# Six-layer transformer forward pass with mixed attention variants and two MLP layers

A Trainium2 kernel in raw Bass, and a series of changes to it. Each change is traced through the code, then its result is given.

The kernel keeps the activations `X` in SBUF and applies six layers in turn: four attention layers of different kinds and two squared-ReLU MLPs, each behind an RMS norm. Operands of most matmuls are split into a high and a low float32r part, and products of these parts accumulate in eight PSUM banks. Most attention runs as a software pipeline in `run_units`: at each step, older units pass through their later stages (transpose, copy, value product) before newer units get their scores and exponentials. Each engine has a `Queue` whose operations are recorded in program order; a counted `do` adds one to the engine's semaphore and returns a token that other operations wait on. `Ring` and `Slot` objects hand out buffers and carry in `free` the token that the next writer must wait for, and `alias` lays the buffers of different layers over the same SBUF bytes.

## The inputs

The reference program's inputs, by name, type and shape:

~~~text
x: float32 [1, 512, 1024]
l0_norm: float32 [1024]
l0_w_in: float32 [1024, 4096]
l0_w_out: float32 [1024, 1024]
l1_norm: float32 [1024]
l1_w_in: float32 [1024, 1472]
l1_q_a_norm: float32 [256]
l1_w_uq: float32 [256, 1536]
l1_kv_a_norm: float32 [128]
l1_w_ukv: float32 [128, 2048]
l1_q_head_norm: float32 [192]
l1_k_head_norm: float32 [192]
l1_w_out: float32 [1024, 1024]
l2_norm: float32 [1024]
l2_w_in: float32 [1024, 2560]
l2_q_head_norm: float32 [64]
l2_k_head_norm: float32 [64]
l2_sinks: float32 [16]
l2_w_out: float32 [1024, 1024]
l3_norm: float32 [1024]
l3_w_in: float32 [1024, 4096]
l3_w_out: float32 [1024, 1024]
mix_norm_g_2: float32 [2, 1024]
mlp_norm_g_2: float32 [2, 1024]
even_w_in_2: float32 [1, 1024, 2268]
even_cmp_pe_2: float32 [1, 2, 32, 64]
even_cmp_w1_2: float32 [1, 2, 2048, 256]
even_cmp_w2_2: float32 [1, 2, 256, 64]
even_w_out_2: float32 [1, 1024, 1024]
odd_w_in_2: float32 [1, 1024, 3072]
odd_lambda_2: float32 [1, 4, 64]
odd_subln_g_2: float32 [1, 128]
odd_w_out_2: float32 [1, 1024, 1024]
mlp_w_up_2: float32 [2, 1024, 4096]
mlp_w_down_2: float32 [2, 4096, 1024]
final_norm_g_2: float32 [1024]
~~~

## The kernel

This version passes the check below. Parts that the changes do not touch are left out, as marked.

~~~python
import math
from contextlib import ExitStack
import numpy as np
import concourse.bass as bass
from concourse import mybir
F32 = mybir.dt.float32
FR = mybir.dt.float32r
BF16 = mybir.dt.bfloat16
ALU = mybir.AluOpType
ACT = mybir.ActivationFunctionType
AX = mybir.AxisListType
T = 512
NT = 4
DM = 1024
KT = 8
EPS = 1e-6
NEG = -1e30
TAKEN = -3e38
BW = 1024
NR, NS = 2, 3
LAMBDA_INIT = 0.8 - 0.6 * math.exp(-0.3)
F32_MAX = float(np.finfo(np.float32).max)
SQ_MAX = float(np.float32(1.8446743e19))
SUM_MAX = F32_MAX * 2.0 ** -16
CONST = {"ident": 0, "ones": 128, "ntri": 256, "nones": 384, "rot": 512, "mnat": 640, "mstick": 768,
         "cmask": 896, "cos_a": 1920, "sin_a": 2432, "cos_b": 2944, "sin_b": 3456}
CONST_W = 3968
GAIN = {}
GAIN_W = 0
# ... lines 30 to 34 left out
class Queue:
    def __init__(self, sem):
        self.sem, self.n, self.ops, self.seen = sem, 0, [], {}
# ... lines 38 to 48 left out
    def do(self, fn, *toks, inc=True):
        self.wait(*toks)
        if not inc:
            self.ops.append(fn)
            return None
        self.n += 1
        self.ops.append(lambda e, s=self.sem: fn(e).then_inc(s, 1))
        return (self.sem, self.n)
    def play(self, eng):
        for op in self.ops:
            op(eng)
class Slot:
    def __init__(self, ap):
        self.ap, self.free = ap, None
class Ring:
    def __init__(self, slots):
        self.slots, self.i = slots, 0
    def next(self):
        s = self.slots[self.i % len(self.slots)]
        self.i += 1
        return s
def program(nc, A, out, start=0, stop=99):
    ctx = ExitStack()
    with ctx:
        def sb(name, shape, dt=F32):
            return ctx.enter_context(nc.sbuf_tensor(name, shape, dt))
        def sem(name):
            return ctx.enter_context(nc.semaphore(name))
        PE, DV, AC, GP = (Queue(sem(n)) for n in ("s_pe", "s_dve", "s_act", "s_pool"))
        SP = Queue(None)
        X = sb("X", [128, KT, T])
        HH = sb("HH", [128, KT, T], FR)
        HL = sb("HL", [128, KT, T], FR)
        WRAW = [sb(f"WRAW{i}", [128, BW]) for i in range(NR)]
        WH = [sb(f"WH{i}", [128, BW], FR) for i in range(NS)]
        WL = [sb(f"WL{i}", [128, BW], FR) for i in range(NS)]
        def alias(specs):
            with ExitStack() as c:
                return [c.enter_context(nc.sbuf_tensor(n, s, d)) for n, s, d in specs]
        mqlh, mqll, mklh, mkll = alias([("mqlh", [128, 2, T], FR), ("mqll", [128, 2, T], FR),
                                        ("mklh", [128, 1, T], FR), ("mkll", [128, 1, T], FR)])
        SCR = sb("SCR", [128, 3 * 1280])
        ST = sb("ST", [128, 512])
        CF = sb("CF", [128, 640])
        CM = sb("CM", [128, 128])
        CB = sb("CB", [128, 128 * 3 + 1024], BF16)
        ROPE = sb("ROPE", [128, 2, T])
        GC = sb("GC", [128, GAIN_W])
        RS = sb("RS", [128, T])
        TMP = sb("TMP", [128, 4, T])
        EPSC = sb("EPSC", [128, 5])
        ACC = sb("ACC", [128, T])
        EHH, EHL = sb("EHH", [128, 2, 62], FR), sb("EHL", [128, 2, 62], FR)
        MORE = sb("MORE", [128, 2 * T])
        RN = sb("RN", [128, NT])
        l0q, l0k, l0v, l0g = alias([(n, [128, KT, T], F32) for n in ("l0q", "l0k")] +
                                   [("l0v", [128, NT, DM], F32), ("l0g", [128, KT, T], F32)])
        (mlg, mqn, mqr, mkn, mkr, mv) = alias([
            ("mlg", [128, KT, T], F32), ("mqn", [128, 8, T], F32), ("mqr", [128, 4, T], F32),
            ("mkn", [128, 8, T], F32), ("mkr", [128, 4, T], F32), ("mv", [128, NT, DM], F32)])
        mkpe, mksq = MORE[:, 0:T], MORE[:, T:2 * T]
        (eqa, eka, eqi, eki, eqb, eks, ekw, ekc, evc, enat, ebh, ebl, evh, evl, ekcT, evbd, esel, esc) = alias([
            ("eqa", [128, 4, T], F32), ("eka", [128, 2, T], FR), ("eqi", [128, 2, T], F32), ("eki", [128, T], F32),
            ("eqb", [128, 4, T], F32), ("eks", [128, 4, T], FR), ("ekw", [128, 4, T], FR),
            ("ekc", [128, 2, T], F32), ("evc", [128, 2, T], F32), ("enat", [128, NT, 348], F32),
            ("ebh", [128, 16, 62], FR), ("ebl", [128, 16, 62], FR),
            ("evh", [128, 16, 62], FR), ("evl", [128, 16, 62], FR), ("ekcT", [128, 2, 62], F32), ("evbd", [128, 2, 2, 128], F32),
            ("esel", [128, 3, T], BF16), ("esc", [128, 1152], F32)])
        EQ = alias([("under", [128, 25 * T + NT * 348], F32), ("EQ", [128, 7, T], FR)])[1]
        more = [Slot(MORE[:, 512 * i:512 * i + 512]) for i in range(2)]
        esum = MORE[0:62, 512:1024].rearrange("p (w n) -> p w n", w=2)
        EPC = MORE[:, 0:512].rearrange("p (i n) -> p i n", i=2)
        oq, ok, ov = alias([("oq", [128, KT, T], F32), ("ok", [128, KT, T], F32), ("ov", [128, NT, DM], F32)])
        HIDH0, HIDL0, HIDH1, HIDL1 = alias([(f"HID{i}", [128, KT, T], FR) for i in range(4)])
        BANK = [Slot(ctx.enter_context(nc.psum_tensor(f"BANK{i}", [128, T], F32))) for i in range(8)]
        banks = Ring(BANK)
        s_c, s_cf, s_cb, s_rope = (sem(n) for n in ("s_c", "s_cf", "s_cb", "s_rope"))
        s_x = [sem(f"s_x{i}") for i in range(4)]
        s_w = [sem(f"s_w{i}") for i in range(3)]
        s_out = [sem(f"s_out{k}") for k in range(KT)]
        ident, ones, ntri, nones, rot = (CF[:, 128 * i:128 * i + 128] for i in range(5))
        identb, mnat, mstick = (CB[:, 128 * i:128 * i + 128] for i in range(3))
        PCT = ekc[:, :, :]
        cmask = CB[:, 384:384 + 1024].rearrange("p (i h n) -> p i h n", i=NT, h=8)
        stat_at = [0]
        def stats(n):
            a = stat_at[0]
            if a + n > 512:
                a = 0
            stat_at[0] = a + n
            return ST[:, a:a + n]
        def gain(name):
            a, n = GAIN[name]
            return GC[:, a:a + n]
# ... lines 143 to 153 left out
        def constants():
            SP.do(lambda e: e.dma_start(CF[:, :], cst[:, 0:640]).then_inc(s_cf, 16), inc=False)
            SP.do(lambda e: e.dma_start(ROPE[:, :, :].rearrange("p k t -> p (k t)"),
                                        cst[:, 1920:2944]).then_inc(s_rope, 16), inc=False)
            SP.do(lambda e: e.dma_start(SCR[:, 0:1280], cst[:, 640:1920]).then_inc(s_cb, 16), inc=False)
        def bf16_constants():
            t = DV.do(lambda e: e.tensor_copy(CB[:, 0:128], CF[:, 0:128]), (s_cf, 16))
            t = DV.do(lambda e: e.tensor_copy(CB[:, 128:128 * 3 + 1024], SCR[:, 0:1280]), (s_cb, 16))
            t = DV.do(lambda e: e.tensor_copy(CM[:, :], SCR[:, 0:128]))
            for q in (PE, AC, GP, DV):
                q.wait(t, (s_rope, 16))
        def ln_exp():
            AC.do(lambda e: e.preload_act_table_set("natural_log_exp_and_others"), inc=False)
# ... lines 167 to 171 left out
        ready = {}
        at = {"load": 0, "split": 0, "use": 0}
        def load_next():
            b = at["load"]
            if b >= len(stream):
                return
            at["load"] += 1
# ... lines 179 to 196 left out
        def take(kt, cols):
            b = at["use"]
            at["use"] += 1
            assert stream[b][2] == kt * cols, (b, stream[b], kt, cols)
            h = WH[b % NS][:, 0:kt * cols].rearrange("p (k n) -> p k n", k=kt)
            lo = WL[b % NS][:, 0:kt * cols].rearrange("p (k n) -> p k n", k=kt)
            return b, h, lo
        def release(b, tok):
            split_free[b % NS] = tok
            split_next()
# ... lines 207 to 209 left out
        def products(dst, sets, toks, first=True, last=True):
# ... lines 211 to 215 left out
            return tok
        def three(ah, al, bh, bl, ks, oks):
            sets = []
            for k in ks:
                sets += [(ah(k), bh(k), oks[k]), (al(k), bh(k), None), (ah(k), bl(k), None)]
            return sets
# ... lines 222 to 251 left out
        rs = Slot(RS[:, :])
        def split(dh, dl, src, tok, *free):
            th = AC.do(lambda e: e.activation(dh, src, ACT.Copy), tok, *free)
            tl = DV.do(lambda e: e.tensor_tensor(dl, src, dh.bitcast(F32), ALU.subtract), th, tok, *free)
            return [th, tl]
        def split_sb(dh, dl, src, tok, *free):
            th = AC.do(lambda e: e.activation(dh, src, ACT.Copy), tok, *free)
            tl = GP.do(lambda e: e.tensor_tensor(dl, src, dh.bitcast(F32), ALU.subtract), th, tok, *free)
            return [th, tl]
        def inv_rms(dst, bank, width, tok, *free):
            a = AC.do(lambda e: e.activation(dst, bank, ACT.Ln, bias=epsc, scale=1.0 / width), tok, *free)
            b = AC.do(lambda e: e.activation(dst, dst, ACT.Exp, scale=-0.5), a)
            return a, b
        def sum_squares(srcs, toks, rows=128):
            bank = banks.next()
            for i, (src, p0) in enumerate(srcs):
# ... lines 268 to 289 left out
        def h_hi(k):
            return HH[:, k, :]
        def h_lo(k):
            return HL[:, k, :]
        after_tile = []
        def hook():
            now = after_tile[:]
            after_tile.clear()
            for f in now:
                f()
        def norm_h(g, x_ok, h_free):
            h_ok, acc = [], ACC[:, :]
            t = None
            for k in range(KT):
                ok = x_ok[k]
                th = AC.do(lambda e, k=k: e.activation(HH[:, k, :], X[:, k, :], ACT.Copy, scale=g[:, k:k + 1]),
                           ok, h_free)
                tl = DV.do(lambda e, k=k: e.scalar_tensor_tensor(
                    out=HL[:, k, :], in0=X[:, k, :], scalar=g[:, k:k + 1], in1=HH[:, k, :].bitcast(F32),
                    op0=ALU.mult, op1=ALU.subtract), th, ok, h_free)
                h_ok.append([th, tl])
                if k == 0:
                    t = AC.do(lambda e: e.activation(acc, X[:, 0, :], ACT.Square), ok, acc_free[0])
                else:
                    s = tmps.next()
                    tq = AC.do(lambda e, k=k, s=s: e.activation(s.ap, X[:, k, :], ACT.Square), ok, s.free)
                    t = DV.do(lambda e, s=s: e.tensor_tensor(acc, acc, s.ap, ALU.add), t, tq)
                    s.free = t
            def factor():
                bank = banks.next()
                tok = PE.do(lambda e: e.matmul(bank.ap[:, :], ones, acc, start=True, stop=True), t, bank.free, (s_cf, 16))
                acc_free[0] = tok
                s = tmps.next()
                t0 = DV.do(lambda e: e.tensor_scalar(s.ap, bank.ap[:, :], 1.0 / DM, EPS, ALU.mult, ALU.add), tok, s.free)
                a, r = inv_rms(rs.ap, bank.ap[:, :], DM, tok, rs.free, (DV.sem, DV.n))
                bank.free = [a, t0]
                t1 = DV.do(lambda e: e.tensor_tensor(s.ap, s.ap, rs.ap, ALU.mult), t0, r)
                t1 = DV.do(lambda e: e.tensor_tensor(s.ap, s.ap, rs.ap, ALU.mult), t1)
                t1 = DV.do(lambda e: e.tensor_scalar(s.ap, s.ap, -0.5, 1.5, ALU.mult, ALU.add), t1)
                r = DV.do(lambda e: e.tensor_tensor(rs.ap, rs.ap, s.ap, ALU.mult), t1)
                s.free = r
                r_ok[0] = r
                bank2 = banks.next()
                for i in range(NT):
                    tok = PE.do(lambda e, i=i: e.matmul(
                        bank2.ap[:, i:i + 1], RS[0:1, 128 * i:128 * i + 128], ones[0:1, 0:1], start=True, stop=True,
                        skip_group_check=True), r, bank2.free, inc=(i == NT - 1))
                bank2.free = rn_ok[0] = DV.do(lambda e: e.tensor_copy(RN[:, :], bank2.ap[:, 0:NT]), tok)
            after_tile.append(factor)
            return h_ok
        acc_free, r_ok, rn_ok = [None], [None], [None]
        def by_rs(dst, bank, tok, *free):
            return DV.do(lambda e: e.tensor_tensor(dst, bank, RS[0:bank.shape[0], 0:bank.shape[1]], ALU.mult),
                         tok, r_ok[0], *free)
        def by_rn(dst, bank, i, tok, *free):
            return DV.do(lambda e: e.tensor_scalar(dst, bank, RN[:, i:i + 1], None, ALU.mult), tok, rn_ok[0], *free)
        def add_x(m):
            def evac(_, bank, tok):
                t = DV.do(lambda e: e.tensor_tensor(X[:, m, :], X[:, m, :], bank[:, :], ALU.add), tok, x_tok[m])
                x_tok[m] = t
                return t
            return evac
        x_tok = [None] * KT
        def out_proj(h_ok):
            lin_t(KT, KT, h_hi, h_lo, h_ok, lambda m, bank, tok: add_x(m)(m, bank, tok))
            return list(x_tok)
        scr_slots = [Slot(SCR[:, 512 * i:512 * i + 512]) for i in range(7)]
        e_ring = Ring(scr_slots[0:6])
        p_ring = Ring(scr_slots[6:7] + more)
        sc_ring = Ring(BANK[0:4])
        tr_ring = Ring(BANK[4:6])
        o_ring = Ring(BANK[6:8])
        class Unit:
            def __init__(self, n, i, scale=1.0, out=None, rows=None, ok=None, pairs=(), bias=(), v=None, gate=None,
                         gate_ok=None, before=None, close=None, first=True, copy_on=0, a=None, b=None, prep=None,
                         after=None):
                self.n, self.i, self.scale, self.out, self.rows, self.ok = n, i, scale, out, rows, ok
                self.pairs, self.bias, self.v, self.gate, self.gate_ok = pairs, bias, v, gate, gate_ok
                self.before, self.close, self.first, self.copy_on, self.a, self.b = before, close, first, copy_on, a, b
                self.prep, self.after = prep, after
        def u_scores(u):
            u.sc = sc_ring.next()
            sets = [(a, b, slice(0, u.n)) for a, b in u.pairs] + [(identb, b, c) for c, b in u.bias]
            for i, (a, b, c) in enumerate(sets):
                tok = PE.do(lambda e, a=a, b=b, c=c, i=i: e.matmul(
                    u.sc.ap[:, c], a, b, start=(i == 0), stop=(i == len(sets) - 1), skip_group_check=True),
                    u.ok if i == 0 else None, u.sc.free if i == 0 else None, inc=(i == len(sets) - 1))
            u.t = tok
            if u.after:
                u.after(tok)
            if u.prep:
                u.prep()
        halves = (slice(0, 64), slice(64, 128))
        def split_head(b, s, x, src, oks, tok, *free, eng=GP):
            p, o = halves[b], halves[1 - b]
            th = AC.do(lambda e: e.activation(s[p, :], src[p, :], ACT.Copy), tok, *free)
            oks += [th, eng.do(lambda e: e.tensor_tensor(s[o, :], src[p, :], s[p, :].bitcast(F32), ALU.subtract),
                               th, tok, *free)]
            if x is not None:
                oks.append(DV.do(lambda e: e.tensor_tensor(x[p, :], src[p, :], s[p, :].bitcast(F32), ALU.subtract),
                                 th, tok, *free))
                oks.append(AC.do(lambda e: e.activation(x[o, :], src[p, :], ACT.Copy), tok, *free))
        def split_shared(s, x, src, tok, *free):
            p, o = halves
            ta = AC.do(lambda e: e.activation(s[p, :], src[p, :], ACT.Copy), tok, *free)
            tb = AC.do(lambda e: e.activation(x[o, :], src[o, :], ACT.Copy), tok, *free)
            tc = DV.do(lambda e: e.tensor_tensor(x[p, :], src[p, :], s[p, :].bitcast(F32), ALU.subtract), ta, tok, *free)
            td = DV.do(lambda e: e.tensor_tensor(s[o, :], src[o, :], x[o, :].bitcast(F32), ALU.subtract), tb, tok, *free)
            return [ta, tb, tc, td]
        def u_max(u):
            st = stats(4)
            m, nm, sm, r = (st[:, i:i + 1] for i in range(4))
            src = u.sc.ap[:, 0:u.n]
            tm = DV.do(lambda e: e.tensor_reduce(m, src, AX.X, ALU.max), u.t)
            tm = DV.do(lambda e: e.tensor_scalar(nm, m, -u.scale, None, ALU.mult), tm)
            u.e = e_ring.next()
            u.ex, u.r, u.sm = u.e.ap[:, 0:u.n], r, sm
            u.te = AC.do(lambda e: e.activation(u.ex, src, ACT.Exp, bias=nm, scale=u.scale, accum_out=sm), tm, u.e.free)
            u.sc.free = u.te
        def u_recip(u):
            u.tr = DV.do(lambda e: e.reciprocal(u.r, u.sm), u.te)
        def u_scale(u):
            u_recip(u)
            g = 1.0 if u.gate is None else u.gate
            u.tp = GP.do(lambda e: e.tensor_scalar(u.ex, u.ex, u.r, g, ALU.mult, ALU.mult), u.tr, u.gate_ok)
        def u_turn(u):
            u.tr_b = tr_ring.next()
            nb = u.n // 128
            for j in range(nb):
                c = slice(128 * j, 128 * j + 128)
                tok = PE.do(lambda e, c=c: e.transpose(u.tr_b.ap[:, c], u.ex[:, c], ident), u.tp,
                            u.tr_b.free, inc=(j == nb - 1))
            u.e.free = tok
            u.tt = tok
        def u_copy(u):
            u.p = p_ring.next()
            dst, src = u.p.ap[:, 0:u.n], u.tr_b.ap[:, 0:u.n]
            if u.copy_on == 0:
                tc = DV.do(lambda e: e.tensor_copy(dst, src), u.tt, u.p.free)
            else:
                tc = AC.do(lambda e: e.activation(dst, src, ACT.Copy), u.tt, u.p.free)
            u.tr_b.free = tc
            u.tc = tc
        def u_values(u):
            if u.before is not None:
                u.before(u)
            o = u.out
            dst = o.bank.ap[u.rows, 128 * u.i:128 * u.i + 128]
            nb = u.n // 128
            for j in range(nb):
                c = slice(128 * j, 128 * j + 128)
                tok = PE.do(lambda e, j=j, c=c: e.matmul(dst, u.v(j), u.p.ap[:, c], start=(j == 0 and u.first),
                                                         stop=(j == nb - 1), skip_group_check=True),
                            u.tc, inc=(j == nb - 1))
            u.p.free = tok
            if u.close is not None:
                u.close(u, tok)
        def run_units(units, stages=None, each=None):
            stages = stages or [(0, u_scores), (1, u_max), (3, u_scale), (5, u_turn), (6, u_copy), (7, u_values)]
            last = max(lag for lag, _ in stages)
            for step in range(len(units) + last):
                for lag, f in reversed(stages):
                    if 0 <= step - lag < len(units):
                        f(units[step - lag])
                if each:
                    each()
        def schedule(units, fills, ahead):
            for at, fill in fills:
                if at < ahead:
                    fill()
                else:
                    units[at - ahead].prep = fill
        class Out:
            def __init__(self):
                self.bank = None
        def take_bank(u):
            u.out.bank = o_ring.next()
            PE.wait(u.out.bank.free)
# ... lines 468 to 481 left out
        def stick_layer():
# ... lines 483 to 486 left out
            for dst, scale in ((l0q, 0.125), (l0k, 1.0)):
                def evac(m, bank, tok, dst=dst, scale=scale):
                    t = DV.do(lambda e: e.scalar_tensor_tensor(
                        out=dst[:, m, :], in0=bank[:, :], scalar=scale, in1=RS[:, :],
                        op0=ALU.mult, op1=ALU.mult), tok, r_ok[0])
                    qk_ok.append(t)
                    return t
# ... lines 494 to 496 left out
                def evac(i, bank, tok, b=b):
                    t = by_rn(l0v[:, i, 256 * b:256 * b + 256], bank[:, 0:256], i, tok)
                    qk_ok.append(t)
                    return t
                lin_n(256, h_hi, h_lo, h_ok, evac)
            g_ok = []
            def evac(m, bank, tok):
                t = by_rs(l0g[:, m, :], bank[:, :], tok)
                g_ok.append(AC.do(lambda e: e.activation(l0g[:, m, :], l0g[:, m, :], ACT.Silu), t))
                return t
# ... lines 507 to 595 left out
        def mla_layer(x_ok):
# ... lines 597 to 600 left out
            def evac(m, bank, tok):
                lat[m] = by_rs(raw[m], bank[:, :], tok, before)
                return lat[m]
# ... lines 604 to 606 left out
            def evac_g(m, bank, tok):
                t = by_rs(mlg[:, m, :], bank[:, :], tok, before)
                silu_due.append((m, t))
                if steps:
                    steps.pop(0)()
                return t
# ... lines 613 to 631 left out
            def key_rope():
                kpe["sq"] = AC.do(lambda e: e.activation(mksq[:, :], mkpe[:, :], ACT.Square), lat[3])
                t = DV.do(lambda e: e.tensor_scalar(mkpe[:, :], mkpe[:, :], gain("kr"), None, ALU.mult), kpe["sq"])
                rope(mkpe[:, :], mkpe[:, :], t, lambda t: kpe.update(ok=t))
# ... lines 636 to 638 left out
            up_ok = {"q": [], "k": [], "v": []}
            def into(dst, key):
                def f(m, bank, tok):
                    t = DV.do(lambda e: e.tensor_copy(dst(m), bank[:, :]), tok, lat_done, before)
                    up_ok[key].append(t)
                    return t
                return f
# ... lines 646 to 733 left out
        def even_layer(x_ok):
# ... lines 735 to 740 left out
            ok_ = {}
            def roped(dsts, key):
                def f(m, bank, tok):
                    s = tmps.next()
                    t = by_rs(s.ap, bank[:, :], tok, s.free)
                    def done(r):
                        s.free = r
                        ok_.setdefault(key, []).append(r)
# ... lines 749 to 751 left out
            tiles = ([("s", "ka", (eka, 0)), ("r", "qi", lambda: eki[:, :])] +
# ... lines 753 to 757 left out
                     [("s", "kw", (ekw, k)) for k in range(2)])
            def shifted(dst, k, src, tok, key):
                ta = AC.do(lambda e: e.activation(dst[0:64, k, :], src[0:64, :], ACT.Copy), tok, before)
                tb = DV.do(lambda e: e.tensor_copy(dst[64:128, k, 0:T - 1], src[64:128, 1:T]), tok, before)
                ok_.setdefault(key, []).append([ta, tb])
                return [ta, tb]
# ... lines 764 to 792 left out
                def one():
                    m8 = stats(8)
                    t = DV.do(lambda e: e.max(m8, acc), st[0])
                    st[0] = DV.do(lambda e: e.match_replace(acc, m8, acc, TAKEN), t)
                def done():
                    sel_ok[i] = DV.do(lambda e: e.tensor_scalar(esel[:, i - 1, 0:n], acc, TAKEN, NEG,
                                                                ALU.not_equal, ALU.mult), st[0])
                rounds.extend([one] * 16 + [done])
            def tick(n=1):
                for _ in range(n):
                    if rounds:
                        rounds.pop(0)()
# ... lines 805 to 825 left out
            def project_n(c0, w):
                def evac(i, bank, tok):
                    t = by_rn(enat[:, i, c0:c0 + w], bank[:, 0:w], i, tok, before)
                    n_ok.append(t)
                    return t
                lin_n(256, h_hi, h_lo, h_ok, evac)
            def windows(which, src, key):
                raw = SCR[:, 1024 * which:1024 * which + 992].rearrange("p (l n) -> p l n", l=16)
                for g in range(2):
# ... lines 835 to 886 left out
            def weights(i):
# ... lines 888 to 891 left out
                E = s.ap[:, 0:256].rearrange("p (h n) -> p h n", h=8)
                for b in range(2):
                    p = slice(64 * b, 64 * b + 64)
                    bank = banks.next()
                    S = bank.ap[:, 0:128].rearrange("p (h n) -> p h n", h=4)
# ... lines 897 to 910 left out
                def rest():
# ... lines 912 to 918 left out
                    def turn():
                        for g in range(2):
                            tb_ = banks.next()
                            tok = PE.do(lambda e, g=g, tb_=tb_: e.transpose(
                                tb_.ap[:, 0:128], s.ap[:, 128 * g:128 * g + 128], ident), u, tb_.free)
                            tc = AC.do(lambda e, g=g, tb_=tb_: e.activation(PCT[:, g, c], tb_.ap[:, 0:128], ACT.Copy),
                                       tok)
                            tb_.free = tc
# ... lines 927 to 934 left out
            index_ok = list(n_ok)
            low_on[0] = GP
            for i in range(1, NT):
                score(i)
# ... lines 939 to 944 left out
            for b in range(9, 20):
                tick(3 if b < 16 else 1)
                project(b)
                if b < 17:
# ... lines 949 to 960 left out
            low_on[0] = DV
            blocks_done = (PE.sem, PE.n)
            ln_exp()
            tz = DV.do(lambda e: e.memset(evbd[:, :, :, :], 0.0), before)
            vb = []
            for g in range(2):
                bank = banks.next()
                tok = PE.do(lambda e, g=g, bank=bank: e.transpose(
                    bank.ap[0:31, 0:64], ekcT[0:64, 1, 31 * g:31 * g + 31], ident[0:64, 0:64]), c_ok[1], bank.free)
                for j in range(4):
                    vb.append(DV.do(lambda e, g=g, j=j, bank=bank: e.tensor_copy(
                        evbd[32 * j:32 * j + 31, g, j // 2, 64 * (j % 2):64 * (j % 2) + 64],
                        bank.ap[0:31, 0:64]), tok, tz))
                bank.free = vb[-1]
            units = []
            og_ok = [None] * KT
            h_free = []
            q_ring = Ring([Slot(EQ[:, i, :]) for i in range(7)])
            def split_queries(src, m, key):
                slots, oks = [q_ring.next(), q_ring.next()], []
                def fill():
                    for b in range(2):
                        split_head(b, slots[b].ap, None, src[:, m, :], oks, ok_[key], slots[b].free, blocks_done,
                                   eng=DV)
                return slots, oks, fill
            def freed(slot):
                def after(tok):
                    slot.free = tok
                return after
            def close_pair(m):
                def close(u, tok):
                    r = split(HH[:, m, :], HL[:, m, :], u.out.bank.ap[:, :], tok, h_free)
                    u.out.bank.free = r
                    og_ok[m] = r
                return close
            def nsa(m):
                g = m // 2
                o = Out()
                slots, oks, fill = split_queries(eqb, m, "qb")
                fills.append((len(units), fill))
                for i in range(NT):
                    n = 128 * (i + 1)
                    c = slice(128 * i, 128 * i + 128)
                    def open_(u, i=i, g=g, m=m, c=c):
                        if i == 0:
                            take_bank(u)
                        PE.do(lambda e, b=u.out.bank: e.matmul(b.ap[:, c], evbd[:, g, m % 2, :], PCT[:, g, c],
                                                               start=True, stop=False, skip_group_check=True),
                              pc_ok, vb, inc=False)
                    for k, (b, br) in enumerate([(0, 0), (0, 1), (1, 0), (1, 1)]):
                        h = 2 * m + b
                        p = slice(64 * b, 64 * b + 64)
                        kk = (eks, ekw)[br]
                        vo = 64 + 128 * br + 64 * g
                        units.append(Unit(
                            n=n, i=i, scale=0.125, out=o, rows=p, ok=[oks, ok_[("ks", "kw")[br]], n_ok],
                            copy_on=len(units) % 2, first=False,
                            after=freed(slots[b]) if i == NT - 1 else None,
                            pairs=[(slots[b].ap[:, c], kk[:, 2 * g + x, 0:n]) for x in range(2)],
                            bias=[(slice(n - 128, n), mnat)],
                            v=lambda j, vo=vo: enat[:, j, vo:vo + 64],
                            gate=gates[:, i, 3 * h + 1 + br:3 * h + 2 + br], gate_ok=g_ok,
                            before=open_ if k == 0 else None,
                            close=close_pair(4 + m) if i == NT - 1 and k == 3 else None))
            def dsa(m):
                o = Out()
                slots, oks, fill = split_queries(eqa, m, "qa")
                fills.append((len(units), fill))
                for i in range(NT):
                    n = 128 * (i + 1)
                    c = slice(128 * i, 128 * i + 128)
                    for b in range(2):
                        p = slice(64 * b, 64 * b + 64)
                        units.append(Unit(
                            n=n, i=i, scale=0.125, out=o, rows=p, ok=[oks, ok_["ka"], n_ok, sel_ok[i]],
                            copy_on=len(units) % 2,
                            after=freed(slots[b]) if i == NT - 1 else None,
                            pairs=[(slots[b].ap[:, c], eka[:, x, 0:n]) for x in range(2)],
                            bias=[(slice(0, n), mnat if i == 0 else esel[:, i - 1, 0:n])],
                            v=lambda j: enat[:, j, 0:64],
                            before=take_bank if i == 0 and b == 0 else None,
                            close=close_pair(m) if i == NT - 1 and b == 1 else None))
            fills = []
            for m in range(4):
                nsa(m)
            schedule(units, fills, 6)
            project_n(0, 192)
            h_free.append((PE.sem, PE.n))
            run_units(units, each=tick)
            tick(99)
            units.clear()
            fills.clear()
            for m in range(4):
                dsa(m)
            schedule(units, fills, 6)
            run_units(units)
            return out_proj(og_ok)
        def odd_layer(x_ok):
            h_ok = norm_h(gain("mix1"), x_ok, (PE.sem, PE.n))
            before = (PE.sem, PE.n)
            st = stats(8)
            g = gain("lam")
            t = DV.do(lambda e: e.tensor_tensor(st[:, 0:2], g[:, 0:4:2], g[:, 1:4:2], ALU.mult))
# ... lines 1064 to 1066 left out
            bank.free = t
            t = DV.do(lambda e: e.tensor_tensor(st[:, 4:5], st[:, 3:4], st[:, 2:3], ALU.subtract), t)
            nlam = EPSC[:, 2:3]
            t = DV.do(lambda e: e.tensor_scalar(nlam, st[:, 4:5], -LAMBDA_INIT, None, ALU.add), t)
            lam_ok = t
            subg = EPSC[:, 3:4]
            sub_ok = DV.do(lambda e: e.tensor_scalar(subg, gain("sub"), (1.0 - LAMBDA_INIT) * 2.0 ** -8, None, ALU.mult))
            qk_ok = []
            for dst in (oq, ok):
                def evac(m, bank, tok, dst=dst):
                    s = tmps.next()
                    t = by_rs(s.ap, bank[:, :], tok, s.free)
                    def done(r):
                        s.free = r
                        qk_ok.append(r)
                    rope(dst[:, m, :], s.ap, t, done, before)
                    return t
                lin_t(8, KT, h_hi, h_lo, h_ok, evac)
            for b in range(4):
                def evac(i, bank, tok, b=b):
                    t = by_rn(ov[:, i, 256 * b:256 * b + 256], bank[:, 0:256], i, tok, before)
                    qk_ok.append(t)
                    return t
                lin_n(256, h_hi, h_lo, h_ok, evac)
            h_free = (PE.sem, PE.n)
            og_ok = []
            def o_scores(u):
                u.a.ok = u.b.ok = u.ok
                u_scores(u.a)
                u_scores(u.b)
            def o_max(u):
                u_max(u.a)
                u_max(u.b)
            def o_scale(u):
                a, b = u.a, u.b
                u_recip(a)
                u_recip(b)
                f = stats(1)
                t = DV.do(lambda e: e.tensor_tensor(f, b.r, nlam, ALU.mult), b.tr, lam_ok)
                ta = GP.do(lambda e: e.tensor_scalar(a.ex, a.ex, a.r, 1.0, ALU.mult, ALU.mult), a.tr)
                u.tp = DV.do(lambda e: e.scalar_tensor_tensor(out=a.ex, in0=b.ex, scalar=f, in1=a.ex,
                                                              op0=ALU.mult, op1=ALU.add), t, ta)
                b.e.free = u.tp
                u.ex, u.e = a.ex, a.e
            units = []
            for h in range(8):
                o = Out()
                for i in range(NT):
                    n = 128 * (i + 1)
                    c = slice(128 * i, 128 * i + 128)
                    def close(u, tok, h=h, o=o):
                        s, s2 = tmps.next(), tmps.next()
                        t = DV.do(lambda e: e.tensor_scalar(s.ap, o.bank.ap[:, :], SQ_MAX, -SQ_MAX, ALU.min, ALU.max),
                                  tok, s.free)
                        t = AC.do(lambda e: e.activation(s.ap, s.ap, ACT.Square, scale=2.0 ** -8), t)
                        bk = tr_ring.next()
                        tok2 = PE.do(lambda e: e.matmul(bk.ap[:, :], ones, s.ap, start=True, stop=True), t, bk.free)
                        t1 = DV.do(lambda e: e.tensor_scalar(s.ap, bk.ap[:, :], 2.0 ** 67, None, ALU.min), tok2)
                        t2 = DV.do(lambda e: e.tensor_scalar(s2.ap, bk.ap[:, :], 2.0 ** -67, 1.0, ALU.mult, ALU.max),
                                   tok2, s2.free)
                        t1 = AC.do(lambda e: e.activation(s.ap, s.ap, ACT.Ln, bias=epsub, scale=1.0 / 128), t1)
                        t2 = AC.do(lambda e: e.activation(s2.ap, s2.ap, ACT.Ln), t2)
                        t = DV.do(lambda e: e.tensor_tensor(s.ap, s.ap, s2.ap, ALU.add), t1, t2)
                        t = AC.do(lambda e: e.activation(s.ap, s.ap, ACT.Exp, scale=-0.5), t)
                        r_ok = DV.do(lambda e: e.scalar_tensor_tensor(
                            out=s.ap, in0=bk.ap[:, :], scalar=SUM_MAX, in1=s.ap, op0=ALU.is_le, op1=ALU.mult), t)
                        bk.free = r_ok
                        t = DV.do(lambda e: e.scalar_tensor_tensor(out=s2.ap, in0=o.bank.ap[:, :], scalar=subg,
                                                                   in1=s.ap, op0=ALU.mult, op1=ALU.mult),
                                  r_ok, sub_ok)
                        s.free = t
                        o.bank.free = t
                        s2.free = split_sb(HH[:, h, :], HL[:, h, :], s2.ap, t, h_free)
                        og_ok.append(s2.free)
                    def sub(p):
                        return Unit(n=n, i=i, scale=0.125, pairs=[(oq[p, h, c], ok[p, h, 0:n])],
                                    bias=[(slice(n - 128, n), mnat)])
                    u = Unit(n=n, i=i, out=o, a=sub(slice(0, 64)), b=sub(slice(64, 128)), rows=slice(0, 128), ok=qk_ok, copy_on=len(units) % 2,
                             v=lambda j, h=h: ov[:, j, 128 * h:128 * h + 128],
                             before=take_bank if i == 0 else None, close=close if i == NT - 1 else None)
                    units.append(u)
            run_units(units, [(0, o_scores), (1, o_max), (2, o_scale), (3, u_turn), (4, u_copy), (5, u_values)])
            return out_proj(og_ok)
        def mlp_layer(g, x_ok):
            h_ok = norm_h(g, x_ok, (PE.sem, PE.n))
            before = (PE.sem, PE.n)
            hid = [(HIDH0, HIDL0), (HIDH1, HIDL1)]
            used = [before, before]
            filled = [None, None]
            def up(c):
                hh, hl = hid[c % 2]
                done = []
                def evac(m, bank, tok):
                    s = tmps.next()
                    t = DV.do(lambda e: e.scalar_tensor_tensor(out=s.ap, in0=bank[:, :], scalar=0.0, in1=RS[:, :],
                                                               op0=ALU.max, op1=ALU.mult), tok, r_ok[0], s.free)
                    t2 = AC.do(lambda e: e.activation(s.ap, s.ap, ACT.Square), t)
                    s.free = split_sb(hh[:, m, :], hl[:, m, :], s.ap, t2, used[c % 2])
                    done.append(s.free)
                    return t
                lin_t(8, KT, h_hi, h_lo, h_ok, evac)
                filled[c % 2] = done
            def down(c):
                hh, hl = hid[c % 2]
                lin_t(8, KT, lambda k: hh[:, k, :], lambda k: hl[:, k, :], filled[c % 2],
                      lambda m, bank, tok: add_x(m)(m, bank, tok))
                used[c % 2] = (PE.sem, PE.n)
            up(0)
            for c in range(4):
                if c < 3:
                    up(c + 1)
                down(c)
            return list(x_tok)
        layers = [lambda ok_: stick_layer(), mla_layer, even_layer, lambda ok_: mlp_layer(gain("mlp0"), ok_),
                  odd_layer, lambda ok_: mlp_layer(gain("mlp1"), ok_)]
        x_ok = [(s_x[k // 2], 16) for k in range(KT)]
        if start:
            bf16_constants()
# ... lines 1185 to 1188 left out
        def store(k, ap, tok):
            SP.do(lambda e: e.dma_start(out[k], ap).then_inc(s_out[k], 16), tok, inc=False)
            return (s_out[k], 16)
        if stop > 6:
            norm_to(lambda k: X[:, k, :], KT, DM, gain("fin"), store, x_ok, None)
        else:
            for k in range(KT):
                store(k, X[:, k, :], x_ok[k])
        for k in range(KT):
            SP.wait((s_out[k], 16))
        block = ctx.enter_context(nc.Block())
# ... lines 1200 to 1202 left out
        block.scalar(lambda e: AC.play(e))
        block.gpsimd(lambda e: GP.play(e))
def rows(w):
    k, n = w.shape
    return w.reshape(k // 128, 128, n).transpose(1, 0, 2)
def blocks(w):
    r = rows(w)
    cols = BW // r.shape[1]
    return [np.ascontiguousarray(r[:, :, c:c + cols]).reshape(128, -1) for c in range(0, w.shape[1], cols)]
def blocks_n(w, cols=256):
    out = []
    for c in range(0, w.shape[1], cols):
        for k in (0, 512):
            out.append(np.ascontiguousarray(rows(w[k:k + 512, c:c + cols])).reshape(128, -1))
    return out
def constants():
# ... lines 1219 to 1241 left out
    for f, at in ((fa, 1920), (fb, 2944)):
        ang = (pos[None, :] * f[:, None]).astype(np.float32)
        c[:, at:at + 512] = np.tile(np.cos(ang), (4, 1))
        c[:, at + 512:at + 1024] = np.tile(np.sin(ang), (4, 1))
# ... lines 1246 to 1250 left out
    def add(name, parts):
        arrays[name] = np.stack(parts)
        return [(name, i, p.shape[1]) for i, p in enumerate(parts)]
# ... lines 1254 to 1268 left out
    def twice(x):
        return [x, x]
    def group_keys(which):
        return twice(kv[:, which, 0, :]) + twice(kv[:, which, 1, :])
# ... lines 1273 to 1301 left out
    def col(v):
        return v.reshape(-1, 128).T
# ... lines 1304 to 1315 left out
def build(nc, arrays, plan, start=0, stop=99):
    A = {n: nc.dram_tensor(f"in_{n}", a.shape, F32, kind="ExternalInput").ap() for n, a in arrays.items()}
    A["plan"] = plan
    o = nc.dram_tensor("out_x", (KT, 128, T), F32, kind="ExternalOutput").ap()
    program(nc, A, o, start, stop)
# ... lines 1321 to 1330 left out
~~~

## The check

Each version is built for the chip and then run in the instruction-level simulator with its race detector on. The run must end, and the outputs must be finite and agree with the reference within bounds. A version can fail by a data race (a PSUM bank conflict among them), a semaphore race, a deadlock, NaN or inf, wrong values, a read of memory that it has not written, or a refusal by the build. The simulator fills memory that was never written with NaN and refuses most reads of bytes that still belong to an earlier tile.

## Change 1, to the kernel above

~~~diff
--- before.py
+++ after.py
@@ -118,7 +118,8 @@
         more = [Slot(MORE[:, 512 * i:512 * i + 512]) for i in range(2)]
         esum = MORE[0:62, 512:1024].rearrange("p (w n) -> p w n", w=2)
         EPC = MORE[:, 0:512].rearrange("p (i n) -> p i n", i=2)
-        oq, ok, ov = alias([("oq", [128, KT, T], F32), ("ok", [128, KT, T], F32), ("ov", [128, NT, DM], F32)])
+        oq, ok, ov, OS, OE = alias([("oq", [128, KT, T], F32), ("ok", [128, KT, T], F32), ("ov", [128, NT, DM], F32),
+                                    ("OS", [128, 12, T], FR), ("OE", [128, 4, T], F32)])
         HIDH0, HIDL0, HIDH1, HIDL1 = alias([(f"HID{i}", [128, KT, T], FR) for i in range(4)])
         BANK = [Slot(ctx.enter_context(nc.psum_tensor(f"BANK{i}", [128, T], F32))) for i in range(8)]
         banks = Ring(BANK)
@@ -380,15 +381,14 @@
             if u.prep:
                 u.prep()
         halves = (slice(0, 64), slice(64, 128))
-        def split_head(b, s, x, src, oks, tok, *free, eng=GP):
+        def split_head(b, s, x, src, oks, tok, *free):
             p, o = halves[b], halves[1 - b]
             th = AC.do(lambda e: e.activation(s[p, :], src[p, :], ACT.Copy), tok, *free)
-            oks += [th, eng.do(lambda e: e.tensor_tensor(s[o, :], src[p, :], s[p, :].bitcast(F32), ALU.subtract),
+            oks += [th, DV.do(lambda e: e.tensor_tensor(s[o, :], src[p, :], s[p, :].bitcast(F32), ALU.subtract),
                                th, tok, *free)]
             if x is not None:
-                oks.append(DV.do(lambda e: e.tensor_tensor(x[p, :], src[p, :], s[p, :].bitcast(F32), ALU.subtract),
-                                 th, tok, *free))
                 oks.append(AC.do(lambda e: e.activation(x[o, :], src[p, :], ACT.Copy), tok, *free))
+                oks.append(AC.do(lambda e: e.activation(x[p, :], s[o, :].bitcast(F32), ACT.Copy), oks[-2], *free))
         def split_shared(s, x, src, tok, *free):
             p, o = halves
             ta = AC.do(lambda e: e.activation(s[p, :], src[p, :], ACT.Copy), tok, *free)
@@ -980,8 +980,7 @@
                 slots, oks = [q_ring.next(), q_ring.next()], []
                 def fill():
                     for b in range(2):
-                        split_head(b, slots[b].ap, None, src[:, m, :], oks, ok_[key], slots[b].free, blocks_done,
-                                   eng=DV)
+                        split_head(b, slots[b].ap, None, src[:, m, :], oks, ok_[key], slots[b].free, blocks_done)
                 return slots, oks, fill
             def freed(slot):
                 def after(tok):
@@ -1094,6 +1093,10 @@
                 u.a.ok = u.b.ok = u.ok
                 u_scores(u.a)
                 u_scores(u.b)
+                if u.after:
+                    u.after(u.b.t)
+                if u.prep:
+                    u.prep()
             def o_max(u):
                 u_max(u.a)
                 u_max(u.b)
@@ -1101,16 +1104,29 @@
                 a, b = u.a, u.b
                 u_recip(a)
                 u_recip(b)
-                f = stats(1)
-                t = DV.do(lambda e: e.tensor_tensor(f, b.r, nlam, ALU.mult), b.tr, lam_ok)
-                ta = GP.do(lambda e: e.tensor_scalar(a.ex, a.ex, a.r, 1.0, ALU.mult, ALU.mult), a.tr)
-                u.tp = DV.do(lambda e: e.scalar_tensor_tensor(out=a.ex, in0=b.ex, scalar=f, in1=a.ex,
-                                                              op0=ALU.mult, op1=ALU.add), t, ta)
+                u.f = stats(1)
+                u.tf = DV.do(lambda e: e.tensor_tensor(u.f, b.r, nlam, ALU.mult), b.tr, lam_ok)
+                u.ta = GP.do(lambda e: e.tensor_scalar(a.ex, a.ex, a.r, 1.0, ALU.mult, ALU.mult), a.tr)
+            def o_join(u):
+                a, b = u.a, u.b
+                u.tp = DV.do(lambda e: e.scalar_tensor_tensor(out=a.ex, in0=b.ex, scalar=u.f, in1=a.ex,
+                                                              op0=ALU.mult, op1=ALU.add), u.tf, u.ta)
                 b.e.free = u.tp
                 u.ex, u.e = a.ex, a.e
             units = []
+            fills = []
+            splits = Ring([Slot(OS[:, 6 * i:6 * i + 6, :]) for i in range(2)])
             for h in range(8):
                 o = Out()
+                split, oks = splits.next(), []
+                def fill(h=h, split=split, oks=oks):
+                    for b in range(2):
+                        split_head(b, split.ap[:, 3 * b, :], None, oq[:, h, :], oks, qk_ok, split.free)
+                        split_head(b, split.ap[:, 3 * b + 1, :], split.ap[:, 3 * b + 2, :], ok[:, h, :], oks,
+                                   qk_ok, split.free)
+                def used(tok, split=split):
+                    split.free = tok
+                fills.append((len(units), fill))
                 for i in range(NT):
                     n = 128 * (i + 1)
                     c = slice(128 * i, 128 * i + 128)
@@ -1145,7 +1161,11 @@
                              v=lambda j, h=h: ov[:, j, 128 * h:128 * h + 128],
                              before=take_bank if i == 0 else None, close=close if i == NT - 1 else None)
                     units.append(u)
-            run_units(units, [(0, o_scores), (1, o_max), (2, o_scale), (3, u_turn), (4, u_copy), (5, u_values)])
+            schedule(units, fills, 3)
+            e_ring.slots, was = e_ring.slots + [Slot(OE[:, i, :]) for i in range(4)], e_ring.slots
+            run_units(units, [(0, o_scores), (1, o_max), (2, o_scale), (3, o_join), (4, u_turn), (5, u_copy),
+                              (6, u_values)])
+            e_ring.slots = was
             return out_proj(og_ok)
         def mlp_layer(g, x_ok):
             h_ok = norm_h(g, x_ok, (PE.sem, PE.n))
~~~

In the odd layer this change adds buffers OS and OE, fills OS with high and low parts of oq and ok through a reworked split_head, gives e_ring four more slots and moves the join of the two softmaxes to its own stage. Two things are to be checked: whether each rewrite of an OS slot follows all earlier accesses to it, and whether each e_ring slot stays untouched until o_join or u_turn has read it.

`fill` writes an OS slot with AC copies and DV subtractions. Only these calls read it: the subtraction reads `s[p, :]` after `th`, and the copy into `x[p, :]` reads `s[o, :]` after `oks[-2]`, the DV token. The score matmuls still read `oq` and `ok`. No Unit receives `used`, so `split.free` stays None.

Head 0's fill is recorded before step 0 and head 2's at step 5; later fills of one slot lie eight steps apart. In between, `o_max` makes an AC exp wait for `tm`, a DV token behind the fill's subtractions, and `u_recip` makes DV wait for `u.te`, behind the fill's copies. Both queues are FIFO, so each rewrite follows every earlier access.

`e_ring` has 6 + 4 = 10 slots and a unit takes two in `o_max`. Unit k takes its pair at step k+1, unit k+5 the same pair at step k+6. `o_join` sets `b.e.free = u.tp` at step k+3 and `u_turn` frees the other slot at step k+4. The later exp waits for `u.e.free`, so both reads come first.

Verdict: it passes the check.

Result: the version passed the check.

## Change 2, on top of change 1

~~~diff
--- before.py
+++ after.py
@@ -1154,10 +1154,12 @@
                         o.bank.free = t
                         s2.free = split_sb(HH[:, h, :], HL[:, h, :], s2.ap, t, h_free)
                         og_ok.append(s2.free)
-                    def sub(p):
-                        return Unit(n=n, i=i, scale=0.125, pairs=[(oq[p, h, c], ok[p, h, 0:n])],
+                    def sub(b):
+                        return Unit(n=n, i=i, scale=0.125,
+                                    pairs=[(split.ap[:, 3 * b, c], split.ap[:, 3 * b + x, 0:n]) for x in (1, 2)],
                                     bias=[(slice(n - 128, n), mnat)])
-                    u = Unit(n=n, i=i, out=o, a=sub(slice(0, 64)), b=sub(slice(64, 128)), rows=slice(0, 128), ok=qk_ok, copy_on=len(units) % 2,
+                    u = Unit(n=n, i=i, out=o, a=sub(0), b=sub(1), rows=slice(0, 128), ok=oks,
+                             copy_on=len(units) % 2, after=used if i == NT - 1 else None,
                              v=lambda j, h=h: ov[:, j, 128 * h:128 * h + 128],
                              before=take_bank if i == 0 else None, close=close if i == NT - 1 else None)
                     units.append(u)
~~~

This change makes the odd layer's score matmuls read the split queries and keys in OS instead of oq and ok, waits on oks, and passes used as the unit's after. Two things are to be checked: whether the two products per half sum the high and low terms that the reference needs, and whether split.free holds the last score matmul's token before the fill that reuses the slot is recorded.

For half b, index 3b of the slot holds the query: high part on `p`, low part on `o`. Index 3b+1 holds the key in that same layout. Index 3b+2 is `x`: `x[p, :]` is a copy of the key's low part and `x[o, :]` a rounded copy of `src[p, :]`, the high part. The two entries of `pairs` contract all 128 partitions. With x = 1 they give high·high + low·low, with x = 2 high·low + low·high. Their sum is the full product of query and key, and all twelve tokens of the fill are in `oks`, which the first matmul waits for.

Head h's last unit is 4h+3. At that step `o_scores` calls `u.after(u.b.t)`, the PE token of the head's last score matmul, and `used` stores it in `split.free`. `schedule(units, fills, 3)` puts the fill of head h+2 on unit 4(h+2)-3 = 4h+5, two steps later. `fill` reads `split.free` when called, so its writes wait for that token; PE completes matmuls in order, so every earlier score read is done.

Verdict: it passes the check.

Result: the version passed the check.

## Change 3, on top of change 2

~~~diff
--- before.py
+++ after.py
@@ -1093,10 +1093,6 @@
                 u.a.ok = u.b.ok = u.ok
                 u_scores(u.a)
                 u_scores(u.b)
-                if u.after:
-                    u.after(u.b.t)
-                if u.prep:
-                    u.prep()
             def o_max(u):
                 u_max(u.a)
                 u_max(u.b)
~~~

This change removes from o_scores the calls of u.after and u.prep on the outer unit, while the odd layer's scores still read OS. Two things are to be checked: whether each head's fill is recorded before the score matmuls that read its slot and wait on its oks, and whether a slot of splits is rewritten only after the score matmuls of its previous head.

`schedule(units, fills, 3)` calls a fill at once only where `at < 3`, which is head 0. Heads 1 to 7 go to `units[at - ahead].prep`, that is units 1, 5, up to 25. These are outer units; `u_scores` is called on `u.a` and `u.b`, whose `prep` is None. With the two calls gone from `o_scores`, no line runs fills 1 to 7. Their `oks` lists stay empty, so unit 4, the first of head 1, waits for no fill.

No OS slot is rewritten at all, so the second place has nothing to order.

Unit 4 takes its query from index 6 of OS and its first key from index 7. `oq`, `ok` and `ov` fill 3 × 16384 = 49152 bytes, so OS starts at byte 49152 of the shared area and index 6 at 61440. HID3 covers bytes 49152 to 65536 and was written as `HIDL1` by the first MLP layer. Indices 6 and 7 lie inside it, so unit 4 reads bytes that still belong to the earlier tensor. Head 2 would read head 0's stale slot, but only from unit 8 on.

Verdict: it reads memory that it has not written, or goes out of bounds.

Result: the version read memory that it had not written, or went out of bounds.

~~~text
RuntimeError: Attempt to read data for sbuf tensor OS (id: 69) accessed memory that's potentially conflicting with
  - HID3 (line 87, 
~~~

## Change 4, on top of change 2

~~~diff
--- before.py
+++ after.py
@@ -381,14 +381,15 @@
             if u.prep:
                 u.prep()
         halves = (slice(0, 64), slice(64, 128))
-        def split_head(b, s, x, src, oks, tok, *free):
+        def split_head(b, s, x, src, oks, tok, *free, eng=GP):
             p, o = halves[b], halves[1 - b]
             th = AC.do(lambda e: e.activation(s[p, :], src[p, :], ACT.Copy), tok, *free)
-            oks += [th, DV.do(lambda e: e.tensor_tensor(s[o, :], src[p, :], s[p, :].bitcast(F32), ALU.subtract),
+            oks += [th, eng.do(lambda e: e.tensor_tensor(s[o, :], src[p, :], s[p, :].bitcast(F32), ALU.subtract),
                                th, tok, *free)]
             if x is not None:
+                oks.append(DV.do(lambda e: e.tensor_tensor(x[p, :], src[p, :], s[p, :].bitcast(F32), ALU.subtract),
+                                 th, tok, *free))
                 oks.append(AC.do(lambda e: e.activation(x[o, :], src[p, :], ACT.Copy), tok, *free))
-                oks.append(AC.do(lambda e: e.activation(x[p, :], s[o, :].bitcast(F32), ACT.Copy), oks[-2], *free))
         def split_shared(s, x, src, tok, *free):
             p, o = halves
             ta = AC.do(lambda e: e.activation(s[p, :], src[p, :], ACT.Copy), tok, *free)
@@ -980,7 +981,8 @@
                 slots, oks = [q_ring.next(), q_ring.next()], []
                 def fill():
                     for b in range(2):
-                        split_head(b, slots[b].ap, None, src[:, m, :], oks, ok_[key], slots[b].free, blocks_done)
+                        split_head(b, slots[b].ap, None, src[:, m, :], oks, ok_[key], slots[b].free, blocks_done,
+                                   eng=DV)
                 return slots, oks, fill
             def freed(slot):
                 def after(tok):
~~~

This change gives split_head its eng argument back with GP as default, computes x[p, :] by a DV subtraction instead of an ACT copy, and passes eng=DV from the even layer. Two things are to be checked: whether the odd layer's GP subtraction may read partitions p and write s[o, :] on the other half, and whether every write of an OS slot is covered by a token in oks.

With `eng=GP` the odd layer puts `s[o, :] = src[p, :] - s[p, :]` on GP four times per fill. For b = 0 it reads partitions 0 to 63 and writes 64 to 127; for b = 1 it reads 64 to 127 and writes 0 to 63. Each has 64 channels, which the race detector deals to the Q7 cores from the operand's first partition, so in the b = 1 key subtraction core 0 reads 64 to 79.

Every write of OS has its token in `oks`: two per query and four per key, twelve per fill.

That list holds back PE alone. Head 1's fill is recorded at step 1, and the next GP instruction is unit 0's `u.ta` at step 2, on 128 partitions, where core 4 reads 64 to 79. It waits for `a.tr`, whose chain of `u.te`, `tm` and scores reaches, of the GP subtractions, only head 0's; unit 4 is the first to wait for head 1's. By the Trainium skill's "GPSIMD Engine Reference", one Pool instruction does not hold back another core's next one. Cores 0 and 4 can read the same sixteen partitions together, unordered, which can corrupt data: a race.

Verdict: it fails with a data race.

Result: the version failed with a data race.

~~~text
RaceCondition: Serialization hazard (Pool instruction with Q7 core 0 reading SBUF partitions 64-79 then Pool instruction with Q7 core 4 reading SBUF partitions 64-79): the earlier instruction is Pool instruction #255 and engine Pool is only synchronized with Pool instructions through #251 when the current instruction issues; two Q7 cores both reading, or both writing, the same 16 SBUF partitions at the same time can corrupt data and hang the Pool engine (seen on trn2 hardware). Make the Pool engine wait for the earlier instruction's completion before it issues the current one.
Earlier instruction:
I-17448 :  PL TensorTensor wait:S[s_act]>=855 out=[dt.float32r@OS_set+5120:[[6144, 64], [1, 512]]] in=[dt.float32@ok_set+262656:[[4096, 64], [1, 512]], dt.float32@OS_set+398336:[[6144, 64], [1, 512]]] op=AluOpType.subtract  update:S[s_pool]++1
[cut]
~~~

## Change 5, on top of change 1

~~~diff
--- before.py
+++ after.py
@@ -387,8 +387,9 @@
             oks += [th, DV.do(lambda e: e.tensor_tensor(s[o, :], src[p, :], s[p, :].bitcast(F32), ALU.subtract),
                                th, tok, *free)]
             if x is not None:
+                oks.append(GP.do(lambda e: e.tensor_tensor(x[p, :], src[p, :], s[p, :].bitcast(F32), ALU.subtract),
+                                 th, tok, *free))
                 oks.append(AC.do(lambda e: e.activation(x[o, :], src[p, :], ACT.Copy), tok, *free))
-                oks.append(AC.do(lambda e: e.activation(x[p, :], s[o, :].bitcast(F32), ACT.Copy), oks[-2], *free))
         def split_shared(s, x, src, tok, *free):
             p, o = halves
             ta = AC.do(lambda e: e.activation(s[p, :], src[p, :], ACT.Copy), tok, *free)
@@ -1093,10 +1094,6 @@
                 u.a.ok = u.b.ok = u.ok
                 u_scores(u.a)
                 u_scores(u.b)
-                if u.after:
-                    u.after(u.b.t)
-                if u.prep:
-                    u.prep()
             def o_max(u):
                 u_max(u.a)
                 u_max(u.b)
~~~

This change computes x[p, :] in split_head by a GP subtraction instead of an ACT copy, and removes the calls of u.after and u.prep from o_scores. Two things are to be checked: whether every byte that the odd layer's score matmuls read is written without the fills given to prep, and whether the GP writes into OS are ordered against the later HID writes over the same bytes.

The score pairs are still `oq[p, h, c]` and `ok[p, h, 0:n]`, and `u.ok` is `qk_ok`. No matmul reads OS, so the missing fills leave no score byte unwritten.

`schedule` runs only head 0's fill, because `0 < 3`; it records two GP subtractions. They stand ahead of every `u.ta` in the GP queue, `o_join` waits for `u.ta`, the transposes wait for `u.tp`, and the HID writes wait for `before`, a PE count taken after them. That order holds.

The gap lies inside GP. The b = 1 subtraction reads `src[p, :]` and `s[p, :]` on partitions 64 to 127 with 64 channels; the race detector deals them from the first partition, so core 0 has 64 to 79. The next GP instruction is unit 0's `u.ta`, on 128 partitions, where core 4 has 64 to 79. It waits for `a.tr`, which reaches back through `u.te`, `tm` and scores that wait for `qk_ok`, never for the fill's GP tokens. The Trainium skill's "GPSIMD Engine Reference" gives no barrier between cores of consecutive Pool instructions, so both cores can read those partitions at once, which can corrupt data: a race.

Verdict: it fails with a data race.

Result: the version failed with a data race.

~~~text
RaceCondition: Serialization hazard (Pool instruction with Q7 core 0 reading SBUF partitions 64-79 then Pool instruction with Q7 core 4 reading SBUF partitions 64-79): the earlier instruction is Pool instruction #249 and engine Pool is only synchronized with Pool instructions through #247 when the current instruction issues; two Q7 cores both reading, or both writing, the same 16 SBUF partitions at the same time can corrupt data and hang the Pool engine (seen on trn2 hardware). Make the Pool engine wait for the earlier instruction's completion before it issues the current one.
Earlier instruction:
I-17287 :  PL TensorTensor wait:S[s_act]>=847 out=[dt.float32r@OS_set+395776:[[6144, 64], [1, 512]]] in=[dt.float32@ok_set+262144:[[4096, 64], [1, 512]], dt.float32@OS_set+395264:[[6144, 64], [1, 512]]] op=AluOpType.subtract  update:S[s_pool]++1
[cut]
~~~
